# A change to a kernel

A Trainium2 kernel in raw Bass. Each change is traced through the code before it is run; then its result is given, and at the end why.

## The inputs

From the reference program:

~~~python
D_MODEL = 2048
BATCH = 1
SEQ = 256
DEPTH = 2
CHUNK = 64
N_A_LAYERS = DEPTH // 2
N_B_LAYERS = DEPTH - N_A_LAYERS
HG_KDIM = 128
HG_HEADS = D_MODEL // HG_KDIM
HG_VDIM = D_MODEL // HG_HEADS
HG_FDIM = HG_HEADS * HG_KDIM
HG_BLOCK = CHUNK // 4
FOX_HDIM = 128
FOX_HEADS = D_MODEL // FOX_HDIM
Q_BLOCK = 128
FORGET_BIAS_INIT = 2.0
EPS = 1e-6
DEPTH_2 = 1
RNN_WIDTH = D_MODEL
RNN_BLOCKS = 16
CONV_WIDTH = 4
RG_C = 8.0
N_HEADS = 16
HEAD_DIM = D_MODEL // N_HEADS
KV_RANK = 512
IDX_HEADS = 16
IDX_DIM = 64
TOPK_MAX = 256
PEER_HEADS = 8
PEER_KEYS = 128
PEER_EXPERTS = PEER_KEYS * PEER_KEYS
PEER_QDIM = 256
PEER_TOPK = 16
PEER_CHUNK = 128
SPLITS = (RNN_WIDTH, N_HEADS * HEAD_DIM, KV_RANK, IDX_HEADS * IDX_DIM, IDX_DIM, IDX_HEADS, D_MODEL, D_MODEL)
IN_WIDTH = sum(SPLITS)
_drawn_inputs = setup_inputs
def setup_inputs(seed=0):
    out = dict(first_inputs(seed))
    for name, value in second_inputs(seed + 1).items():
        if name != "x":
            out[name + "_2"] = value
    return out
def setup_inputs(seed=0):
    import zlib
    import numpy as np
    out = dict(_drawn_inputs(seed))
    spreads = {}
    factors = {'k_norm_w': 3.372,
     'b_q_norm_w': 3.721,
     'b_out_norm_w': 2.962,
     'rg_ba_2': 19.397,
     'rg_bx_2': 11.483,
     'kv_norm_g_2': 4.129,
     'idx_ln_g_2': 3.333,
     'idx_ln_b_2': 5.631,
     'conv_b_2': 3.027,
     'norm_ffn_g_2': 3.403}
    for name, (base, spread) in spreads.items():
        noise = np.random.default_rng([zlib.crc32(name.encode()), seed]).standard_normal(out[name].shape)
        drawn = base * np.exp(spread * noise) if base else spread * noise
        out[name] = __import__('jax').numpy.asarray(drawn.astype(out[name].dtype))
    for name, factor in factors.items():
        out[name] = (out[name] * factor).astype(out[name].dtype)
    return out
~~~

## The kernel

This version passes the check below. Parts that the changes do not touch are left out, as marked.

~~~python
from contextlib import ExitStack
import concourse.bass as bass
from concourse import mybir
ALU = mybir.AluOpType
ACT = mybir.ActivationFunctionType
AX = mybir.AxisListType
F32 = mybir.dt.float32
F32R = mybir.dt.float32r
I32 = mybir.dt.int32
U32 = mybir.dt.uint32
ds = bass.ds
P = 128
D = 2048
T = 256
KC = D // P
NT = T // P
# ... lines 17 to 19 left out
W2 = 2 * T
EPS = 1e-6
HD_SCALE = float(P) ** -0.5
# ... lines 23 to 29 left out
IDX_DIM = 64
TOPK = min(256, T // 4)
RG_C = 8.0
# ... lines 33 to 56 stand in the diff
SPLIT_AT = {"A": 0, "F": 8, "C": 24, "Q": 32}
MIX_AT = {"A": 0, "F": PAIRS, "C": 2 * PAIRS}
def past_zero(value):
    return not isinstance(value, int) or value > 0
# ... lines 61 to 67 stand in the diff
            return stack.enter_context(nc.sbuf_tensor(name, shape, dt))
        def sem(name):
            return ctx.enter_context(nc.semaphore(name))
        def sb(name, shape, dt=F32):
            return sb_in(ctx, name, shape, dt)
# ... lines 73 to 81 stand in the diff
        ones = sb("ones", [P, P])
        eps = sb("eps", [P, 1])
        lb = sb("lb", [P, KC])
        omlb = sb("omlb", [P, KC])
        rg_c = sb("rg_c", [P, KC])
        qw = sb("qw", [P, 1])
# ... lines 88 to 97 stand in the diff
        lo_ready = sem("lo_ready")
        mm_done = sem("mm_done")
        pool_passed = sem("pool_passed")
        sp_passed = sem("sp_passed")
        params_in = sem("params_in")
        bias_in = sem("bias_in")
        x_in = sem("x_in")
        consts_ready = sem("consts_ready")
        lb_e_ready = sem("lb_e_ready")
# ... lines 107 to 119 left out
        def per_stage(stage, names):
            return {n: sem(f"{stage}_{n}") for n in names.split()}
# ... lines 122 to 126 left out
        sX = per_stage("X", "ckv_read csq_ready css_done crs_ready ckv_ready kw_ready kc_ready krs_ready "
                            "kn_ready kt_done kt_ready qi_ready rel_done relu_ready relu_used")
# ... lines 129 to 139 stand in the diff
        q_a = sb_in(m, "q_a", [P, W2])
        QL = [sb_in(m, f"QL{n}", [P, W2]) for n in range(LEVELS + 1)]
        KL = [sb_in(m, f"KL{n}", [P, W2]) for n in range(LEVELS + 1)]
        TL = [sb_in(m, f"TL{n}", [P, W2 >> n]) for n in range(LEVELS)]
        lmask = sb_in(m, "lmask", [P, LEVELS, P // 2])
        AT = sb_in(m, "AT", [P, 2 * NT, P])
# ... lines 146 to 216 left out
        nmax_c = sb_in(m, "nmax_c", [P, 4])
# ... lines 218 to 263 stand in the diff
            return t[:, ds(j, n), :].rearrange("p k t -> p (k t)")
# ... lines 265 to 270 left out
        def _(eng):
            def load(i, c, src):
                if past_zero(unit(i, c, 2, 2 - 2 * RAW)):
                    eng.wait_ge(lo_ready, unit(i, c, 2, 2 - 2 * RAW))
                    eng.sem_inc(sp_passed, 1)
                eng.dma_start(raw[:, c % RAW, :], src).then_inc(w_loaded[c % RAW], 16)
            def one(w, n):
                return w[ds(n, 1)].rearrange("o p n -> p (o n)")
            def pairs(stage, sources, more=None):
                def body(i):
                    for r, (w, at) in enumerate(sources):
                        for j in range(2):
                            load(i, BASE[stage] + 2 * r + j, one(w, i * 2 + (at + j)))
                        if r == 1 and more is not None:
                            more(i)
# ... lines 286 to 303 left out
            def small(i):
# ... lines 305 to 309 left out
                for j in range(2):
                    eng.dma_start(uk[:, j], w_uk[ds(i * 2 + j, 1)].rearrange("h (c p) d -> p (h c) d", p=P)).then_inc(sC["small_in"], 16)
                    eng.dma_start(uv[:, :, j], w_uv[ds(i * 2 + j, 1)].rearrange("h (c p) d -> p (h c) d", p=P)).then_inc(sC["small_in"], 16)
                for dst, src in ((wa, rg_wa), (wx, rg_wx)):
                    eng.dma_start(dst[:, :, :], src[ds(i * 2, 2)].rearrange("n c d -> c n d")).then_inc(sC["small_in"], 16)
            pairs("C", [(w_in_c, 0), (w_in_c, HEADS), (w_in_c, 2 * HEADS), (w_in_c, 3 * HEADS)], small)
            row("OC", w_out_c, KC)
# ... lines 317 to 329 stand in the diff
            eng.memset(eps[:, :], EPS)
# ... lines 331 to 334 left out
            eng.affine_select(out=ident[:, :], in_=ident[:, :], pattern=[[-1, P]], compare_op=ALU.not_equal, fill=1.0,
                              base=0, channel_multiplier=1)
# ... lines 337 to 339 left out
            for l in range(LEVELS):
                h, nb = 1 << l, P >> (l + 1)
                v = lmask[:, l, :].rearrange("p (b r) -> p b r", r=h)
                eng.affine_select(out=v, in_=v, pattern=[[-2 * h, nb], [0, h]], compare_op=ALU.is_ge, fill=0.0,
                                  base=0, channel_multiplier=1)
            eng.drain()
            for l in range(LEVELS):
                h, nb = 1 << l, P >> (l + 1)
                v = lmask[:, l, :].rearrange("p (b r) -> p b r", r=h)
# ... lines 349 to 355 stand in the diff
                    k = slice(half * KC // 2, (half + 1) * KC // 2)
                    eng.wait_ge(hi_ready, i * (2 * RAW) + (2 * c + half + 1))
                    eng.tensor_tensor(wl[c % 2][:, k, :], raw[:, c % RAW, :].rearrange("p (k n) -> p k n", k=KC)[:, k, :],
                                      wh[c % 2][:, k, :].bitcast(F32), ALU.subtract).then_inc(lo_ready, 1)
            with eng.Fori(0, ALL_UNITS // RAW) as i:
                for c in range(RAW):
# ... lines 362 to 398 stand in the diff
                h_, l_ = wh[c % 2], wl[c % 2]
                for half in range(2):
                    eng.wait_ge(lo_ready, unit(i, c, 2, half + 1))
                    for k in range(half * KC // 2, (half + 1) * KC // 2):
                        if fresh is not None and k % 2 == 0:
                            eng.wait_ge(fresh[0], fresh[1] + k // 2 + 1)
                        eng.matmul(out, h_[:, k, :], high[:, k, :], start=(k == 0), stop=False)
                        eng.matmul(out, h_[:, k, :], low[:, k, :], start=False, stop=False)
                        last = eng.matmul(out, l_[:, k, :], high[:, k, :], start=False, stop=(k == KC - 1))
                    last.then_inc(mm_done, 1)
# ... lines 409 to 411 left out
            def product_tok(i, c, out, high, low, n=P, fresh=None):
                h_, l_ = wh[c % 2], wl[c % 2]
                for half in range(2):
                    eng.wait_ge(lo_ready, unit(i, c, 2, half + 1))
                    for k in range(half * KC // 2, (half + 1) * KC // 2):
                        if fresh is not None and k % 2 == 0:
                            eng.wait_ge(fresh[0], fresh[1] + k // 2 + 1)
                        for t in range(NT):
                            tt = slice(t * P, (t + 1) * P)
                            eng.matmul(out[t], high[:, k, tt], h_[:, k, 0:n], start=(k == 0 and t == 0), stop=False,
                                       skip_group_check=True)
                            eng.matmul(out[t], high[:, k, tt], l_[:, k, 0:n], start=False, stop=False, skip_group_check=True)
                            last = eng.matmul(out[t], low[:, k, tt], h_[:, k, 0:n], start=False, stop=(k == KC - 1),
                                              skip_group_check=True)
# ... lines 426 to 687 left out
            out_projection("OC", "C", "Q")
# ... lines 689 to 704 stand in the diff
                    eng.wait_ge(s["kt_ready"], 1)
                if past_zero(g - 1):
                    eng.wait_ge(s["sc_ready"], g - 1)
# ... lines 708 to 711 left out
                last.then_inc(s["sc_done"], 1)
            for g in range(PEER_HEADS):
                if past_zero(g - 3):
                    eng.wait_ge(s["qp_ready"], g - 3)
                for j in range(2):
                    product(0, BASE["Q"] + 2 * g + j, B[g % 4][:, j * T:(j + 1) * T], hh, hl,
                            (hl_ready, SPLIT_AT["Q"]) if g == 0 and j == 0 else None)
# ... lines 719 to 742 stand in the diff
                eng.activation(out, src, ACT.Ln, bias=eps[0:out.shape[0], 0:1], scale=scale)
                eng.drain()
                return eng.activation(out, out, ACT.Exp, scale=-0.5)
            def high_part(i, c):
                eng.wait_ge(w_loaded[c % RAW], i * (PER_PAIR // RAW * 16) + (c // RAW + 1) * 16)
                for half in range(2):
                    k = slice(half * KC // 2, (half + 1) * KC // 2)
                    if past_zero(unit(i, c, 2, half - 3)):
                        eng.wait_ge(mm_done, unit(i, c, 2, half - 3))
                    eng.activation(wh[c % 2][:, k, :], raw[:, c % RAW, :].rearrange("p (k n) -> p k n", k=KC)[:, k, :],
                                   ACT.Copy).then_inc(hi_ready, 1)
# ... lines 754 to 943 left out
            for g in range(4):
# ... lines 945 to 947 left out
                eng.activation(qi[:, g % 2, :], B[3 if g % 2 == 0 else 0][:, :], ACT.Copy,
                               scale=float(IDX_DIM) ** -0.5).then_inc(s["qi_ready"], 1)
# ... lines 950 to 953 left out
            def c_body(i, first):
# ... lines 955 to 963 left out
                eng.activation(qT_c[:, :, :].rearrange("p h t -> p (h t)"), B[1][:, :], ACT.Copy,
                               scale=HD_SCALE).then_inc(s["q_ready"], 1)
# ... lines 966 to 1000 left out
            out_stage("OC", "Q")
# ... lines 1002 to 1017 stand in the diff
                eng.activation(qp[:, g % 2, :, :].rearrange("p n t -> p (n t)"), B[g % 4][:, :], ACT.Copy).then_inc(s["qp_ready"], 1)
            def keep_scores(g):
                eng.wait_ge(s["sc_done"], g + 1)
                eng.activation(S12[:, :, g, :], B[4 + g % 2][:, :].rearrange("p (t n) -> p t n", t=NT), ACT.Copy).then_inc(s["sc_ready"], 1)
            for g in range(PEER_HEADS):
# ... lines 1023 to 1061 stand in the diff
                eng.wait_ge(rstd_ready, NORM_AT[name] + 1)
                for n, (dst, high, weight) in enumerate(outs):
# ... lines 1064 to 1090 left out
            lam = prm[:, PRM["lam"]:PRM["lam"] + KC]
# ... lines 1092 to 1129 left out
            def decays(i):
# ... lines 1131 to 1141 left out
                for l in range(LEVELS):
# ... lines 1143 to 1145 left out
                    k0_, k1_ = halves(KL[l][:, :], h), halves(KL[l + 1][:, :], h)
# ... lines 1147 to 1354 left out
            outputs_low("C", PAIRS - 1, 1)
# ... lines 1356 to 1367 stand in the diff
                    eng.max(vals[n][:, 0:8], src[n])
                eng.drain()
                for n in range(len(src)):
                    eng.max_index(inds[n][:, 0:8], vals[n][:, 0:8], src[n])
                    eng.match_replace(scratch[n], vals[n][:, 0:8], src[n], TAKEN)
                eng.drain()
                for n in range(len(src)):
                    eng.max(vals[n][:, 8:16], scratch[n])
                eng.drain()
# ... lines 1377 to 1389 stand in the diff
                    eng.tensor_copy(work[n][:, :], S12[:, tile, ds(h, 1), n * P:(n + 1) * P].rearrange("p o k -> p (o k)"))
                eng.drain()
# ... lines 1392 to 1414 stand in the diff
                eng.tensor_copy(gsum[:, 0, :], t_[:, :, 0])
                eng.drain()
                eng.tensor_tensor(t_, t_, gsum[:, 0, :].unsqueeze(2).broadcast_to(k), ALU.subtract).then_inc(s["sub_ready"], 1)
                eng.wait_ge(s["gexp_ready"], tile + 1)
                eng.tensor_reduce(gsum[:, 0, :], t_, AX.X, ALU.add)
                eng.drain()
                eng.reciprocal(gsum[:, 1, :], gsum[:, 0, :])
# ... lines 1422 to 1471 stand in the diff
    from concourse.bass_utils import run_bass_kernel_spmd
# ... lines 1473 to 1477 left out
    def wide(v):
        return np.reshape(v, (KC, P)).T
# ... lines 1480 to 1486 stand in the diff
    i_q = 2 * D + KV_RANK
    i_k = i_q + IDX_HEADS * IDX_DIM
    i_g = i_k + IDX_DIM + IDX_HEADS
    arrays = {
# ... lines 1491 to 1496 left out
        "w_latent": units(w_c[:, 2 * D:i_q]), "w_ikey": units(w_c[:, i_k:i_g]), "w_iquery": units(w_c[:, i_q:i_k]),
# ... lines 1498 to 1510 stand in the diff
~~~

## The check

Each version is built for the chip and then run in the instruction-level simulator with its race detector on. The run must end, and the outputs must be finite and agree with the reference within bounds. A version can fail by a data race, a semaphore race, a deadlock, NaN or inf, wrong values, a read of memory that it has not written, or a refusal by the build. The simulator fills memory that was never written with NaN and refuses most reads of bytes that still belong to an earlier tile. The race detector takes semaphore waits and drains, with what follows from them, as order. Queue order serves between TensorE's matmuls and transposes, except in the row-tile case below; on another engine it does not order a compute instruction's write after an earlier compute instruction's read, whatever the distance. It also counts as data races, when nothing orders them, two engines on one PSUM bank and 32-partition quadrant, reads included; two matmuls from different row tiles of one tiling mode into one bank and quadrant; and two Pool instructions in which different Q7 cores both read or both write the same 16 partitions, the cores being counted from each operand's start partition. A wait on an engine's compute instruction covers its earlier compute instructions. Most reads of SBUF or PSUM bytes last written under another tensor's name are refused, padding included.

## Change 1, to the kernel above

~~~diff
--- before.py
+++ after.py
@@ -33,24 +33,29 @@
 PEER_HEADS = 8
 PEER_TOPK = 16
 SLOTS_PER_TOKEN = PEER_HEADS * PEER_TOPK
-GB = 4
+BJ = 32
+BLOCKS = P // BJ
+TG = T // BJ
+FH = KC // 2
 PRM = {}
 for _n in ("a_norm", "a_lb", "a_onorm", "kv_norm", "b_norm", "b_onorm", "mix", "cw0", "cw1", "cw2", "cw3",
-           "cb", "ba", "bx", "lam", "ffn"):
+           "cb", "ba", "bx", "lam", "ffn", "fin"):
     PRM[_n] = len(PRM) * KC
-PRM["k_norm"] = 16 * KC
+PRM["k_norm"] = 17 * KC
 PRM["q_norm"] = PRM["k_norm"] + 1
 PRM["ckv"] = PRM["q_norm"] + 1
 PRM["idx_g"] = PRM["ckv"] + RC
 PRM["idx_b"] = PRM["idx_g"] + 1
 NPRM = PRM["idx_b"] + 1
-UNITS = {"A": 64, "OA": 16, "FG": 1, "F": 64, "OF": 16, "X": 13, "C": 64, "OC": 16, "Q": 16}
+UNITS = {"A": 64, "OA": 16, "FG": 1, "F": 64, "OF": 16, "X": 13, "C": 64, "OC": 16, "Q": 16,
+         "U0": 32, "U1": 32, "V0": 32, "U2": 32, "V1": 32, "U3": 32, "V2": 32, "V3": 32}
 BASE = {}
 _n = 0
 for _k, _v in UNITS.items():
     BASE[_k] = _n
     _n += _v
 ALL_UNITS = _n
+PEER_ORDER = [(_k[0], int(_k[1])) for _k in UNITS if _k[0] in "UV"]
 PER_PAIR = 8
 RAW = 4
 NORM_AT = {"A": 0, "F": 1, "C": 2, "Q": 3}
@@ -61,7 +66,7 @@
 def unit(i, c, per_unit, more):
     return i * (PER_PAIR * per_unit) + (c * per_unit + more)
 def program(nc, x_fm, prm_h, f_bias_h, w_in_a, w_out_a, w_fgate, w_kv, w_in_b, w_out_b, w_latent, w_ikey, w_iquery, w_in_c,
-            rg_wa, rg_wx, w_uk, w_uv, w_out_c, w_q, keys1, keys2, peer_u, peer_v, g_ffn, g_fin, out):
+            rg_wa, rg_wx, w_uk, w_uv, w_out_c, w_q, keys1, keys2, peer_u, peer_v, out):
     ctx = ExitStack()
     with ctx:
         def sb_in(stack, name, shape, dt=F32):
@@ -73,9 +78,8 @@
         xT = sb("xT", [P, KC, T])
         hh = sb("hh", [P, KC, T], F32R)
         hl = sb("hl", [P, KC, T], F32R)
-        oT = sb("oT", [P, KC, T])
         raw = sb("raw", [P, RAW, KC * P])
-        iota16 = sb("iota16", [P, PEER_TOPK])
+        iota = sb("iota", [P, P])
         prm = sb("prm", [P, NPRM])
         fbias = sb("fbias", [HEADS, 1])
         ident = sb("ident", [P, P])
@@ -88,10 +92,11 @@
         sp = sb("sp", [P, 8, KC])
         tri = sb("tri", [P, SC])
         rstd = sb("rstd", [P, T])
-        sq = sb("sq", [P, 2, W2])
-        wsets = ExitStack()
-        wh = [sb_in(wsets, f"wh{n}", [P, KC, P], F32R) for n in range(2)]
-        wl = [sb_in(wsets, f"wl{n}", [P, KC, P], F32R) for n in range(2)]
+        wh = [sb(f"wh{n}", [P, KC, P], F32R) for n in range(2)]
+        wl = [sb(f"wl{n}", [P, KC, P], F32R) for n in range(2)]
+        layers = ExitStack()
+        oT = sb_in(layers, "oT", [P, KC, T])
+        sq = sb_in(layers, "sq", [P, 2, W2])
         B = [ctx.enter_context(nc.psum_tensor(f"bank{b}", [P, 512], F32)) for b in range(8)]
         w_loaded = [sem(f"w_loaded{s}") for s in range(RAW)]
         hi_ready = sem("hi_ready")
@@ -129,11 +134,9 @@
         sC = per_stage("C", "small_in xr_read xc_ready rg_done ri_read la_ready ex_ready prod_ready root_ready q_ready "
                             "kv_done kT_ready v_ready rsig_ready asig_ready mix_ready s_done nmax_ready e_done "
                             "p_ready pt_done pt_ready o_done o_read")
-        sQ = per_stage("Q", "keys_in kt_done kt_ready xtr_done xtok_ready g_in tss_ready trs_ready htok_ready "
-                            "qp_ready sc_done sc_ready idx0_ready idx1_ready sub_ready gexp_ready z_ready "
-                            "g_ready diag_ready idx_u_copied idx_v_copied dots_done acc_done fss_ready frs_ready fin_ready stored")
-        u_loaded = [sem(f"u_loaded{b}") for b in range(GB)]
-        v_loaded = [sem(f"v_loaded{b}") for b in range(GB)]
+        sQ = per_stage("Q", "keys_in kt_done kt_ready qp_ready sc_done sc_ready sub_ready gexp_ready routed rt_done "
+                            "ghi_ready slots_ready z_read pairs_ready g_done gated ah_ready al_ready x_added "
+                            "zsq_ready zss_done zrs_ready y_ready stored")
         m = ExitStack()
         f0 = sb_in(m, "f0", [P, W2])
         k0 = sb_in(m, "k0", [P, W2])
@@ -218,46 +221,44 @@
         rsum_c = sb_in(m, "rsum_c", [P, 4])
         rinv_c = sb_in(m, "rinv_c", [P, 4])
         m.close()
-        wsets.close()
+        layers.close()
         m = ExitStack()
-        vrows = sb_in(m, "vrows", [P, GB, D])
-        x_tok = sb_in(m, "x_tok", [P, NT, D])
-        h_tok = sb_in(m, "h_tok", [P, NT, D])
-        keys = sb_in(m, "keys", [P, 2, P])
-        keysT = sb_in(m, "keysT", [P, 2, P])
-        gffn = sb_in(m, "gffn", [P, D])
-        gfin = sb_in(m, "gfin", [P, D])
-        tstat = sb_in(m, "tstat", [P, 4, NT])
-        qp = sb_in(m, "qp", [P, 2, 2, T])
-        work = [sb_in(m, f"work{n}", [P, P]) for n in range(2)]
-        rest = [sb_in(m, f"rest{n}", [P, P]) for n in range(2)]
-        vtop = sb_in(m, "vtop", [P, 2, PEER_TOPK])
-        itop = sb_in(m, "itop", [P, 2, PEER_TOPK], U32)
-        itopf = sb_in(m, "itopf", [P, 2, PEER_TOPK])
-        cand = sb_in(m, "cand", [P, PEER_TOPK * PEER_TOPK])
-        cand2 = sb_in(m, "cand2", [P, PEER_TOPK * PEER_TOPK])
-        ctop = sb_in(m, "ctop", [P, PEER_TOPK])
-        cpos = sb_in(m, "cpos", [P, PEER_TOPK], U32)
-        cab = sb_in(m, "cab", [P, 2, PEER_TOPK], U32)
-        cabf = sb_in(m, "cabf", [P, 2, PEER_TOPK])
-        onehot = sb_in(m, "onehot", [P, 2, PEER_TOPK, PEER_TOPK])
-        epart = sb_in(m, "epart", [P, 2, PEER_TOPK])
-        tops = sb_in(m, "tops", [P, NT, PEER_HEADS, PEER_TOPK])
-        gsum = sb_in(m, "gsum", [P, 2, PEER_HEADS])
-        expert = sb_in(m, "expert", [P, NT, SLOTS_PER_TOKEN], I32)
-        idx_u = sb_in(m, "idx_u", [P, GB], I32)
-        idx_v = sb_in(m, "idx_v", [P, GB], I32)
-        z4 = sb_in(m, "z4", [P, GB])
-        g4 = sb_in(m, "g4", [P, GB])
-        act4 = sb_in(m, "act4", [P, GB])
-        diag = sb_in(m, "diag", [P, GB, P])
-        fss = sb_in(m, "fss", [P, 8])
+        act = sb_in(m, "act", [P, 1, BJ, T])
+        r = ExitStack()
+        S12 = sb_in(r, "S12", [P, NT, PEER_HEADS, 2 * P])
+        keys = sb_in(r, "keys", [P, 2, P])
+        keysT = sb_in(r, "keysT", [P, 2, P])
+        qp = sb_in(r, "qp", [P, 2, 2, T])
+        work = [sb_in(r, f"work{n}", [P, P]) for n in range(2)]
+        rest = [sb_in(r, f"rest{n}", [P, P]) for n in range(2)]
+        vtop = sb_in(r, "vtop", [P, 2, PEER_TOPK])
+        itop = sb_in(r, "itop", [P, 2, PEER_TOPK], U32)
+        itopf = sb_in(r, "itopf", [P, 2, PEER_TOPK])
+        epart = sb_in(r, "epart", [P, 2, PEER_TOPK])
+        cand = sb_in(r, "cand", [P, PEER_TOPK * PEER_TOPK])
+        ctop = sb_in(r, "ctop", [P, PEER_TOPK])
+        cpos = sb_in(r, "cpos", [P, PEER_TOPK], U32)
+        cab = sb_in(r, "cab", [P, 2, PEER_TOPK], U32)
+        cabf = sb_in(r, "cabf", [P, 2, PEER_TOPK])
+        onehot = sb_in(r, "onehot", [P, 2, PEER_TOPK, PEER_TOPK])
+        cand2 = onehot[:, 0].rearrange("p a b -> p (a b)")
+        tops = sb_in(r, "tops", [P, NT, PEER_HEADS, PEER_TOPK])
+        place = sb_in(r, "place", [P, NT, 2, SLOTS_PER_TOKEN])
+        gsum = sb_in(r, "gsum", [P, 2, PEER_HEADS])
+        r.close()
+        act_odd = sb_in(m, "act_odd", [P, 1, BJ, T])
+        acts = [act, act_odd]
+        slotT = sb_in(m, "slotT", [P, 2, T])
+        g_hi = sb_in(m, "g_hi", [P, T], F32R)
+        g_lo = sb_in(m, "g_lo", [P, T])
+        hot_a = [sb_in(m, f"hot_a{n}", [P, TG, P], F32R) for n in range(2)]
+        gate_hi = [sb_in(m, f"gate_hi{n}", [P, TG, BJ], F32R) for n in range(2)]
+        gate_lo = [sb_in(m, f"gate_lo{n}", [P, TG, BJ], F32R) for n in range(2)]
+        ah = [sb_in(m, f"ah{n}", [P, 2, T], F32R) for n in range(2)]
+        al = [sb_in(m, f"al{n}", [P, 2, T], F32R) for n in range(2)]
         m.close()
-        S12 = oT[:, :, :].rearrange("p (n h) t -> p n h t", n=NT)
-        sq_scr = xT[:, 0:8, :].rearrange("p k t -> p (k t)")
-        y_tok = [xT[:, 8 * n:8 * n + 8, :].rearrange("p k t -> p (k t)") for n in range(NT)]
-        ubuf = [raw[:, b, :] for b in range(GB)]
-        vbuf = [vrows[:, b, :] for b in range(GB)]
+        y = act[:, 0].rearrange("p (h j) t -> p h j t", h=2)[:, 0]
+        zsq = act[:, 0, 2 * FH:2 * FH + 4, :].rearrange("p (n k) t -> p n (k t)", n=2)
         def col(name, j):
             return prm[:, ds(j + PRM[name], 1)] if not isinstance(j, int) else prm[:, PRM[name] + j:PRM[name] + j + 1]
         def chunk(t, j, n=1):
@@ -317,13 +318,17 @@
             eng.wait_ge(mixed, MIX_AT["C"] + PAIRS)
             for n, k_ in enumerate((keys1, keys2)):
                 eng.dma_start(keys[:, n, :], k_).then_inc(sQ["keys_in"], 16)
-            eng.dma_start(gffn[:, :], g_ffn.broadcast_to([P, D])).then_inc(sQ["g_in"], 16)
-            eng.dma_start(gfin[:, :], g_fin.broadcast_to([P, D])).then_inc(sQ["g_in"], 16)
             row("Q", w_q, KC)
-            for tile in range(NT):
-                eng.wait_ge(sQ["fin_ready"], tile + 1)
-                eng.dma_start(out[tile * P:(tile + 1) * P, :], y_tok[tile]).then_inc(sQ["stored"], 16)
-            eng.wait_ge(sQ["stored"], 16 * NT)
+            def block_of(name, table, b):
+                with eng.Fori(0, BJ // PER_PAIR) as i:
+                    for c in range(PER_PAIR):
+                        load(i, BASE[f"{name}{b}"] + c, one(table, i * PER_PAIR + (b * BJ + c)))
+            for name, b in PEER_ORDER:
+                block_of(name, peer_u if name == "U" else peer_v, b)
+            for c in range(FH):
+                eng.wait_ge(sQ["y_ready"], c + 1)
+                eng.dma_start(out[:, 2 * c:2 * c + 2, :], y[:, 2 * c:2 * c + 2, :]).then_inc(sQ["stored"], 16)
+            eng.wait_ge(sQ["stored"], 16 * FH)
         @block.gpsimd
         def _(eng):
             eng.memset(ones[:, :], 1.0)
@@ -349,7 +354,7 @@
                 last = eng.affine_select(out=v, in_=v, pattern=[[2 * h, nb], [0, h]], compare_op=ALU.is_ge, fill=0.0,
                                          base=h - 1, channel_multiplier=-1)
             eng.drain().then_inc(consts_ready, 1)
-            eng.iota(iota16[:, :], pattern=[[1, PEER_TOPK]], base=0, channel_multiplier=0,
+            eng.iota(iota[:, :], pattern=[[1, P]], base=0, channel_multiplier=0,
                      allow_small_or_imprecise_dtypes=True).then_inc(consts_ready, 1)
             def low_part(i, c):
                 for half in range(2):
@@ -362,37 +367,6 @@
                     low_part(i, c)
             for c in range(ALL_UNITS % RAW):
                 low_part(ALL_UNITS // RAW, c)
-            eng.wait_ge(mm_done, 2 * ALL_UNITS)
-            def gather(idx, j, tile, table, bufs, used, copied, landed):
-                n = tile * (SLOTS_PER_TOKEN // GB) + j
-                for b in range(GB):
-                    if past_zero((n - 1) * GB + b + 1):
-                        eng.wait_ge(used, (n - 1) * GB + b + 1)
-                    eng.tensor_copy(idx[:, b:b + 1], expert[:, tile, ds(j * GB + b, 1)]).then_inc(copied, 1)
-                    eng.wait_ge(copied, n * GB + b + 1)
-                    eng.sem_inc(pool_passed, 1)
-                    eng.indirect_dma_start(out=bufs[b], out_offset=None, in_=table,
-                                           in_offset=bass.IndirectOffsetOnAxis(ap=idx[:, b:b + 1], axis=0)
-                                           ).then_inc(landed[b], 16)
-            def gather_u(tile, j):
-                gather(idx_u, j, tile, peer_u, ubuf, sQ["dots_done"], sQ["idx_u_copied"], u_loaded)
-            def gather_v(tile, j):
-                gather(idx_v, j, tile, peer_v, vbuf, sQ["acc_done"], sQ["idx_v_copied"], v_loaded)
-            turns = SLOTS_PER_TOKEN // GB
-            eng.wait_ge(sQ["idx0_ready"], PEER_HEADS)
-            gather_u(0, 0)
-            gather_u(0, 1)
-            gather_v(0, 0)
-            with eng.Fori(2, turns) as j:
-                gather_u(0, j)
-                gather_v(0, j - 1)
-            eng.wait_ge(sQ["idx1_ready"], PEER_HEADS)
-            gather_u(1, 0)
-            gather_v(0, turns - 1)
-            with eng.Fori(1, turns) as j:
-                gather_u(1, j)
-                gather_v(1, j - 1)
-            gather_v(1, turns - 1)
         @block.tensor
         def _(eng):
             def product(i, c, out, high, low, fresh=None):
@@ -689,16 +663,8 @@
             s = sQ
             eng.wait_ge(s["keys_in"], 32)
             for n in range(2):
-                last = eng.transpose(B[5][:, n * P:(n + 1) * P], keys[:, n, :], ident[:, :])
+                last = eng.transpose(B[6][:, n * P:(n + 1) * P], keys[:, n, :], ident[:, :])
             last.then_inc(s["kt_done"], 1)
-            for n in range(2 * 4):
-                t, quarter = n // 4, n % 4
-                b = 6 + n % 2
-                if past_zero(n - 1):
-                    eng.wait_ge(s["xtok_ready"], n - 1)
-                for c in range(4):
-                    last = eng.transpose(B[b][:, c * P:(c + 1) * P], xT[:, 4 * quarter + c, t * P:(t + 1) * P], ident[:, :])
-                last.then_inc(s["xtr_done"], 1)
             def key_scores(g):
                 eng.wait_ge(s["qp_ready"], g + 1)
                 if g == 0:
@@ -719,24 +685,73 @@
                 if g >= 1:
                     key_scores(g - 1)
             key_scores(PEER_HEADS - 1)
-            def accumulate(tile, j, final):
-                n = tile * (SLOTS_PER_TOKEN // GB) + j
-                for b in range(GB):
-                    eng.wait_ge(s["diag_ready"], n * GB + b + 1)
-                    eng.wait_ge(v_loaded[b], (n + 1) * 16)
-                    for c in range(4):
-                        last = eng.matmul(B[4 * tile + c][:, :], diag[:, b, :], vbuf[b][:, c * 512:(c + 1) * 512],
-                                          start=False, stop=(final and b == GB - 1), skip_group_check=True)
-                    last.then_inc(s["acc_done"], 1)
-            eng.wait_ge(s["xtok_ready"], 8)
-            eng.wait_ge(s["sc_ready"], PEER_HEADS)
-            for tile in range(NT):
-                for c in range(4):
-                    eng.matmul(B[4 * tile + c][:, :], ident[:, :], x_tok[:, tile, c * 512:(c + 1) * 512],
-                               start=True, stop=False, skip_group_check=True)
-                with eng.Fori(0, SLOTS_PER_TOKEN // GB - 1) as j:
-                    accumulate(tile, j, False)
-                accumulate(tile, SLOTS_PER_TOKEN // GB - 1, True)
+            def spread(b, i, c):
+                n = i * PER_PAIR + (b * BJ + c)
+                eng.wait_ge(s["pairs_ready"], n + 1)
+                if past_zero(n - 1):
+                    eng.wait_ge(s["gated"], n - 1)
+                for t in range(TG):
+                    o = B[6 + c % 2][:, t * BJ:(t + 1) * BJ]
+                    eng.matmul(o, hot_a[c % 2][:, t, :], gate_hi[c % 2][:, t, :], start=True, stop=False)
+                    last = eng.matmul(o, hot_a[c % 2][:, t, :], gate_lo[c % 2][:, t, :], start=False, stop=True)
+                last.then_inc(s["g_done"], 1)
+            def dots(b, i, c):
+                n = i * PER_PAIR + (b * BJ + c)
+                if past_zero(n - 1):
+                    eng.wait_ge(s["z_read"], n - 1)
+                product(i, BASE[f"U{b}"] + c, B[4 + c % 2][:, 0:T], hh, hl)
+            def u_block(b):
+                def body(i):
+                    for c in range(PER_PAIR):
+                        if b == 0 and c < 2 and isinstance(i, int):
+                            eng.wait_ge(s["sc_ready"], PEER_HEADS - 1 + c)
+                        dots(b, i, c)
+                        if b >= 1:
+                            spread(b - 1, i, c)
+                body(0)
+                with eng.Fori(1, BJ // PER_PAIR) as i:
+                    body(i)
+            def v_block(b):
+                with eng.Fori(0, 2) as f:
+                    for c in range(BJ // 2):
+                        k0_ = BASE[f"V{b}"] + c
+                        eng.wait_ge(s["al_ready"], f * (BJ // 2) + (b * BJ + c + 1))
+                        for j in range(2):
+                            eng.wait_ge(lo_ready, unit(f * 2, k0_, 2, j + 1))
+                            for k in range(FH):
+                                if c == 0 and j == 0 and k % 2 == 0 and b >= 1:
+                                    eng.wait_ge(s["x_added"], f * 4 + (8 * b - 4 + k // 2 + 1))
+                                o = B[k // 2][:, (k % 2) * T:(k % 2 + 1) * T]
+                                h_, l_ = wh[k0_ % 2][:, j * FH + k, :], wl[k0_ % 2][:, j * FH + k, :]
+                                final = c == BJ // 2 - 1 and j == 1
+                                eng.matmul(o, h_, ah[c % 2][:, j, :], start=(c == 0 and j == 0 and k % 2 == 0), stop=False,
+                                           skip_group_check=True)
+                                eng.matmul(o, h_, al[c % 2][:, j, :], start=False, stop=False, skip_group_check=True)
+                                last = eng.matmul(o, l_, ah[c % 2][:, j, :], start=False, stop=final, skip_group_check=True)
+                            last.then_inc(mm_done, 1)
+                        if b == BLOCKS - 2:
+                            spread(BLOCKS - 1, f * 2, c)
+            u_block(0)
+            eng.wait_ge(s["routed"], 1)
+            for t in range(NT):
+                for n in range(2):
+                    eng.transpose(B[6 + t][:, n * P:(n + 1) * P], place[:, t, n, :], ident[:, :])
+                last = eng.transpose(B[6 + t][:, 2 * P:3 * P], tops[:, t].rearrange("p h k -> p (h k)"), ident[:, :])
+            last.then_inc(s["rt_done"], 1)
+            eng.wait_ge(s["slots_ready"], 1)
+            u_block(1)
+            v_block(0)
+            u_block(2)
+            v_block(1)
+            u_block(3)
+            v_block(2)
+            v_block(3)
+            for g in range(FH):
+                eng.wait_ge(s["zsq_ready"], g + 1)
+                for c in range(2):
+                    last = eng.matmul(B[4][:, 0:T], ones[:, :], zsq[:, g % 2, c * T:(c + 1) * T],
+                                      start=(g == 0 and c == 0), stop=(g == FH - 1 and c == 1))
+                last.then_inc(s["zss_done"], 1)
         @block.scalar
         def _(eng):
             def rsqrt(out, src, scale):
@@ -1002,16 +1017,10 @@
             stream_norm("Q", [hh])
             s = sQ
             eng.wait_ge(s["kt_done"], 1)
-            eng.activation(keysT[:, :, :].rearrange("p n k -> p (n k)"), B[5][:, 0:2 * P], ACT.Copy).then_inc(s["kt_ready"], 1)
-            for n in range(8):
-                t, quarter = n // 4, n % 4
-                eng.wait_ge(s["xtr_done"], n + 1)
-                eng.activation(x_tok[:, t, quarter * 512:(quarter + 1) * 512], B[6 + n % 2][:, :], ACT.Copy).then_inc(s["xtok_ready"], 1)
-            eng.drain()
+            eng.activation(keysT[:, :, :].rearrange("p n k -> p (n k)"), B[6][:, 0:2 * P], ACT.Copy).then_inc(s["kt_ready"], 1)
             def evacuate(g):
-                for c in (2 * g + 2, 2 * g + 3):
-                    if c < UNITS["Q"]:
-                        high_part(0, BASE["Q"] + c)
+                high_part(0, BASE["Q"] + 2 * g + 2)
+                high_part(0, BASE["Q"] + 2 * g + 3)
                 eng.wait_ge(mm_done, 2 * (BASE["Q"] + 2 * g + 2))
                 if past_zero(g - 1):
                     eng.wait_ge(s["sc_done"], g - 1)
@@ -1023,39 +1032,58 @@
                 evacuate(g)
                 if g >= 1:
                     keep_scores(g - 1)
-                if g < NT:
-                    eng.activation(sq_scr, x_tok[:, g, :], ACT.Square, accum_out=tstat[:, 0, g:g + 1])
-                    eng.drain()
-                    rsqrt(tstat[:, 1, g:g + 1], tstat[:, 0, g:g + 1], 1.0 / D).then_inc(s["trs_ready"], 1)
             keep_scores(PEER_HEADS - 1)
             def gate_exp(tile):
                 eng.wait_ge(s["sub_ready"], tile + 1)
                 t_ = tops[:, tile].rearrange("p h k -> p (h k)")
                 eng.activation(t_, t_, ACT.Exp).then_inc(s["gexp_ready"], 1)
-            def gelu(tile, j):
-                n = tile * (SLOTS_PER_TOKEN // GB) + j
-                eng.wait_ge(s["z_ready"], n + 1)
-                eng.activation(g4[:, :], z4[:, :], ACT.Gelu).then_inc(s["g_ready"], 1)
+            def gelus(b, i):
+                for c in range(PER_PAIR):
+                    high_part(i, BASE[f"U{b}"] + c + 2)
+                    eng.wait_ge(mm_done, unit(i, BASE[f"U{b}"] + c, 2, 2))
+                    eng.activation(acts[b % 2][:, 0, ds(i * PER_PAIR + c, 1), :].rearrange("p o t -> p (o t)"),
+                                   B[4 + c % 2][:, 0:T], ACT.Gelu).then_inc(s["z_read"], 1)
+            def act_high(b, f, c):
+                eng.wait_ge(mm_done, unit(f * 2, BASE[f"V{b}"] + c, 2, -2))
+                eng.activation(ah[c % 2][:, :, :], acts[b % 2][:, 0, 2 * c:2 * c + 2, :], ACT.Copy).then_inc(s["ah_ready"], 1)
+            def v_highs(b):
+                eng.wait_ge(s["gated"], (b + 1) * BJ)
+                def half(f, highs):
+                    act_high(b, f, 0)
+                    act_high(b, f, 1)
+                    for c in range(BJ // 2):
+                        if c < highs:
+                            high_part(f * 2, BASE[f"V{b}"] + c + 2)
+                        if c < BJ // 2 - 2:
+                            act_high(b, f, c + 2)
+                if b < BLOCKS - 1:
+                    with eng.Fori(0, 2) as f:
+                        half(f, BJ // 2)
+                else:
+                    half(0, BJ // 2)
+                    half(1, BJ // 2 - 2)
+            with eng.Fori(0, 3) as i:
+                gelus(0, i)
             gate_exp(0)
-            with eng.Fori(0, PEER_HEADS) as j:
-                gelu(0, j)
             gate_exp(1)
-            with eng.Fori(PEER_HEADS, SLOTS_PER_TOKEN // GB) as j:
-                gelu(0, j)
-            def final_norm(tile):
-                eng.wait_ge(s["acc_done"], (tile + 1) * SLOTS_PER_TOKEN)
-                for c in range(4):
-                    eng.activation(x_tok[:, tile, c * 512:(c + 1) * 512], B[4 * tile + c][:, :], ACT.Square,
-                                   accum_out=fss[:, 4 * tile + c:4 * tile + c + 1])
-                eng.drain().then_inc(s["fss_ready"], 1)
-                eng.wait_ge(s["tss_ready"], tile + 1)
-                rsqrt(tstat[:, 3, tile:tile + 1], tstat[:, 2, tile:tile + 1], 1.0 / D).then_inc(s["frs_ready"], 1)
-            gelu(1, 0)
-            gelu(1, 1)
-            final_norm(0)
-            with eng.Fori(2, SLOTS_PER_TOKEN // GB) as j:
-                gelu(1, j)
-            final_norm(1)
+            gelus(0, 3)
+            eng.wait_ge(s["rt_done"], 1)
+            for t in range(NT):
+                last = eng.activation(g_hi[:, t * P:(t + 1) * P], B[6 + t][:, 2 * P:3 * P], ACT.Copy)
+            last.then_inc(s["ghi_ready"], 1)
+            for name, b in PEER_ORDER[1:]:
+                if name == "U":
+                    with eng.Fori(0, BJ // PER_PAIR) as i:
+                        gelus(b, i)
+                else:
+                    v_highs(b)
+            for g in range(FH):
+                eng.wait_ge(s["x_added"], 8 * BLOCKS - 8 + g + 1)
+                if past_zero(g - 1):
+                    eng.wait_ge(s["zss_done"], g - 1)
+                eng.activation(zsq[:, g % 2, :], chunk(xT, 2 * g, 2), ACT.Square).then_inc(s["zsq_ready"], 1)
+            eng.wait_ge(s["zss_done"], FH)
+            rsqrt(rstd[:, :], B[4][:, 0:T], 1.0 / D).then_inc(s["zrs_ready"], 1)
         @block.vector
         def _(eng):
             def stream_norm(name, outs):
@@ -1356,12 +1384,6 @@
             add_to_stream("OC", "Q")
             stream_norm("Q", [(hl, hh, "ffn")])
             s = sQ
-            eng.wait_ge(s["g_in"], 32)
-            for t in range(NT):
-                eng.wait_ge(s["trs_ready"], t + 1)
-                last = eng.scalar_tensor_tensor(out=h_tok[:, t, :], in0=x_tok[:, t, :], scalar=tstat[:, 1, t:t + 1], in1=gffn[:, :],
-                                                op0=ALU.mult, op1=ALU.mult)
-            eng.drain()
             eng.wait_ge(consts_ready, 2)
             def top16(vals, inds, src, scratch):
                 for n in range(len(src)):
@@ -1377,13 +1399,20 @@
                 for n in range(len(src)):
                     eng.max_index(inds[n][:, 8:16], vals[n][:, 8:16], scratch[n])
                 eng.drain()
-            def pick(n, table, where):
+            def pick(tables, wheres, outs):
                 k = [P, PEER_TOPK, PEER_TOPK]
-                eng.tensor_tensor(onehot[:, n], where.unsqueeze(2).broadcast_to(k), iota16[:, :].unsqueeze(1).broadcast_to(k), ALU.is_equal)
-                eng.drain()
-                eng.tensor_tensor(onehot[:, n], onehot[:, n], table.unsqueeze(1).broadcast_to(k), ALU.mult)
-                eng.drain()
-                eng.tensor_reduce(epart[:, n, :], onehot[:, n], AX.X, ALU.add)
+                for n in range(2):
+                    eng.tensor_tensor(onehot[:, n], wheres[n].unsqueeze(2).broadcast_to(k),
+                                      iota[:, 0:PEER_TOPK].unsqueeze(1).broadcast_to(k), ALU.is_equal)
+                eng.drain()
+                for n in range(2):
+                    eng.tensor_tensor(onehot[:, n], onehot[:, n], tables[n].unsqueeze(1).broadcast_to(k), ALU.mult)
+                eng.drain()
+                for n in range(2):
+                    eng.tensor_reduce(epart[:, n, :], onehot[:, n], AX.X, ALU.add)
+                eng.drain()
+                for n in range(2):
+                    eng.tensor_copy(outs[n], epart[:, n, :])
             def route(tile, h):
                 eng.wait_ge(s["sc_ready"], h + 1)
                 for n in range(2):
@@ -1392,23 +1421,20 @@
                 top16([vtop[:, 0, :], vtop[:, 1, :]], [itop[:, 0, :], itop[:, 1, :]], [work[0][:, :], work[1][:, :]],
                       [rest[0][:, :], rest[1][:, :]])
                 k = [P, PEER_TOPK, PEER_TOPK]
-                eng.tensor_scalar(itopf[:, 0, :], itop[:, 0, :], float(P), None, ALU.mult)
-                eng.tensor_copy(itopf[:, 1, :], itop[:, 1, :])
+                eng.tensor_copy(itopf[:, :, :], itop[:, :, :])
                 eng.tensor_tensor(cand[:, :].rearrange("p (a b) -> p a b", a=PEER_TOPK), vtop[:, 0, :].unsqueeze(2).broadcast_to(k),
                                   vtop[:, 1, :].unsqueeze(1).broadcast_to(k), ALU.add)
                 eng.drain()
-                top16([ctop[:, :]], [cpos[:, :]], [cand[:, :]], [cand2[:, :]])
+                top16([ctop[:, :]], [cpos[:, :]], [cand[:, :]], [cand2])
                 eng.tensor_scalar(cab[:, 0, :], cpos[:, :], 4, None, ALU.logical_shift_right)
                 eng.tensor_scalar(cab[:, 1, :], cpos[:, :], PEER_TOPK - 1, None, ALU.bitwise_and)
                 eng.drain()
                 eng.tensor_copy(cabf[:, :, :], cab[:, :, :])
                 eng.drain()
-                for n in range(2):
-                    pick(n, itopf[:, n, :], cabf[:, n, :])
-                eng.drain()
-                eng.tensor_tensor(expert[:, tile, ds(h * PEER_TOPK, PEER_TOPK)], epart[:, 0, :], epart[:, 1, :], ALU.add)
+                pick([itopf[:, n, :] for n in range(2)], [cabf[:, n, :] for n in range(2)],
+                     [place[:, tile, n, ds(h * PEER_TOPK, PEER_TOPK)] for n in range(2)])
                 eng.tensor_copy(tops[:, tile, ds(h, 1), :].rearrange("p o k -> p (o k)"), ctop[:, :])
-                eng.drain().then_inc(s["idx0_ready"] if tile == 0 else s["idx1_ready"], 1)
+                eng.drain()
             def gates(tile):
                 k = [P, PEER_HEADS, PEER_TOPK]
                 t_ = tops[:, tile]
@@ -1422,50 +1448,91 @@
                 eng.drain()
                 eng.tensor_tensor(t_, t_, gsum[:, 1, :].unsqueeze(2).broadcast_to(k), ALU.mult)
                 eng.drain()
-            def dots(tile, j):
-                n = tile * (SLOTS_PER_TOKEN // GB) + j
-                for b in range(GB):
-                    eng.wait_ge(u_loaded[b], (n + 1) * 16)
-                    if b == 0:
-                        if past_zero(n):
-                            eng.wait_ge(s["g_ready"], n)
-                    eng.tensor_tensor_reduce(out=ubuf[b], in0=ubuf[b], in1=h_tok[:, tile, :], scale=1.0, scalar=0.0,
-                                             op0=ALU.mult, op1=ALU.add, accum_out=z4[:, b:b + 1]).then_inc(s["dots_done"], 1)
-                eng.drain().then_inc(s["z_ready"], 1)
-                eng.wait_ge(s["g_ready"], n + 1)
-                eng.tensor_tensor(act4[:, :], g4[:, :], tops[:, tile].rearrange("p h k -> p (h k)")[:, ds(j * GB, GB)], ALU.mult)
-                eng.drain()
-                for b in range(GB):
-                    if past_zero((n - 1) * GB + b + 1):
-                        eng.wait_ge(s["acc_done"], (n - 1) * GB + b + 1)
-                    eng.tensor_scalar(diag[:, b, :], ident[:, :], act4[:, b:b + 1], None, ALU.mult).then_inc(s["diag_ready"], 1)
+            def pair_rows(b, i, c):
+                n, p_ = i * PER_PAIR + (b * BJ + c), c % 2
+                if past_zero(n - 1):
+                    eng.wait_ge(s["g_done"], n - 1)
+                tt = ds(i * (PER_PAIR * TG) + c * TG, TG)
+                ka, kb = [P, TG, P], [P, TG, BJ]
+                eng.tensor_tensor(gate_lo[p_][:, :, :], slotT[:, 1, tt].unsqueeze(2).broadcast_to(kb),
+                                  iota[:, b * BJ:(b + 1) * BJ].unsqueeze(1).broadcast_to(kb), ALU.is_equal)
+                eng.tensor_tensor(hot_a[p_][:, :, :], slotT[:, 0, tt].unsqueeze(2).broadcast_to(ka),
+                                  iota[:, :].unsqueeze(1).broadcast_to(ka), ALU.is_equal)
+                eng.drain()
+                one_b = gate_lo[p_][:, :, :].bitcast(F32)
+                eng.tensor_tensor(gate_hi[p_][:, :, :], one_b, g_hi[:, tt].bitcast(F32).unsqueeze(2).broadcast_to(kb), ALU.mult)
+                eng.drain()
+                eng.tensor_tensor(gate_lo[p_][:, :, :], one_b, g_lo[:, tt].unsqueeze(2).broadcast_to(kb),
+                                  ALU.mult).then_inc(s["pairs_ready"], 1)
+            def gate(b, i, c):
+                n = i * PER_PAIR + (b * BJ + c)
+                eng.wait_ge(s["g_done"], n + 1)
+                part = acts[b % 2][:, 0, :, ds(i * (PER_PAIR * TG) + c * TG, TG)]
+                eng.tensor_tensor(part, B[6 + c % 2][:, 0:TG * BJ].rearrange("p (t b) -> p b t", b=BJ), part,
+                                  ALU.mult).then_inc(s["gated"], 1)
+            def gate_turns(b):
+                eng.wait_ge(s["z_read"], (b + 1) * BJ)
+                last_turn = BJ // PER_PAIR - 1
+                with eng.Fori(0, last_turn) as i:
+                    for c in range(PER_PAIR):
+                        gate(b, i, c)
+                        pair_rows(b, i, c + 2)
+                for c in range(PER_PAIR):
+                    gate(b, last_turn, c)
+                    if c < PER_PAIR - 2:
+                        pair_rows(b, last_turn, c + 2)
+                    elif b < BLOCKS - 1:
+                        pair_rows(b + 1, 0, c + 2 - PER_PAIR)
+            def act_low(b, f, c):
+                eng.wait_ge(s["ah_ready"], f * (BJ // 2) + (b * BJ + c + 1))
+                eng.tensor_tensor(al[c % 2][:, :, :], acts[b % 2][:, 0, 2 * c:2 * c + 2, :], ah[c % 2][:, :, :].bitcast(F32),
+                                  ALU.subtract).then_inc(s["al_ready"], 1)
+            def add_experts(b, f):
+                eng.wait_ge(mm_done, unit(f * 2, BASE[f"V{b}"] + BJ // 2 - 1, 2, 2))
+                for n in range(4):
+                    c_ = chunk(xT, f * FH + 2 * n, 2)
+                    eng.tensor_tensor(c_, B[n][:, :], c_, ALU.add).then_inc(s["x_added"], 1)
+            def v_turns(b):
+                with eng.Fori(0, 2) as f:
+                    for c in range(BJ // 2):
+                        act_low(b, f, c)
+                    add_experts(b, f)
             with eng.Fori(0, PEER_HEADS) as h:
                 route(0, h)
             gates(0)
-            dots(0, 0)
-            route(1, 0)
-            with eng.Fori(1, PEER_HEADS) as j:
-                dots(0, j)
-                route(1, j)
+            with eng.Fori(0, PEER_HEADS) as h:
+                route(1, h)
             gates(1)
-            with eng.Fori(PEER_HEADS, SLOTS_PER_TOKEN // GB) as j:
-                dots(0, j)
-            def finish(tile, dst):
-                eng.wait_ge(s["fss_ready"], tile + 1)
-                eng.tensor_reduce(tstat[:, 2, tile:tile + 1], fss[:, 4 * tile:4 * tile + 4], AX.X, ALU.add).then_inc(s["tss_ready"], 1)
-                eng.wait_ge(s["frs_ready"], tile + 1)
-                for c in range(4):
-                    a = slice(c * 512, (c + 1) * 512)
-                    last = eng.scalar_tensor_tensor(out=dst[:, a], in0=B[4 * tile + c][:, :], scalar=tstat[:, 3, tile:tile + 1],
-                                                    in1=gfin[:, a], op0=ALU.mult, op1=ALU.mult)
-                last.then_inc(s["fin_ready"], 1)
-            dots(1, 0)
-            dots(1, 1)
-            finish(0, y_tok[0])
-            with eng.Fori(2, SLOTS_PER_TOKEN // GB) as j:
-                dots(1, j)
-            eng.drain()
-            finish(1, y_tok[1])
+            eng.drain().then_inc(s["routed"], 1)
+            eng.wait_ge(s["ghi_ready"], 1)
+            for t in range(NT):
+                tt = slice(t * P, (t + 1) * P)
+                eng.tensor_copy(slotT[:, :, tt], B[6 + t][:, 0:2 * P].rearrange("p (n k) -> p n k", n=2))
+                eng.tensor_tensor(g_lo[:, tt], B[6 + t][:, 2 * P:3 * P], g_hi[:, tt].bitcast(F32), ALU.subtract)
+            eng.drain().then_inc(s["slots_ready"], 1)
+            pair_rows(0, 0, 0)
+            pair_rows(0, 0, 1)
+            gate_turns(0)
+            v_turns(0)
+            gate_turns(1)
+            v_turns(1)
+            gate_turns(2)
+            b = BLOCKS - 2
+            eng.wait_ge(s["z_read"], BLOCKS * BJ)
+            for f in range(2):
+                for c in range(BJ // 2):
+                    act_low(b, f, c)
+                    gate(b + 1, 0, f * (BJ // 2) + c)
+                    if f * (BJ // 2) + c + 2 < BJ:
+                        pair_rows(b + 1, 0, f * (BJ // 2) + c + 2)
+                add_experts(b, f)
+            v_turns(3)
+            eng.wait_ge(s["zrs_ready"], 1)
+            for g in range(FH):
+                for c in (2 * g, 2 * g + 1):
+                    last = eng.scalar_tensor_tensor(out=y[:, c, :], in0=xT[:, c, :], scalar=col("fin", c), in1=rstd[:, :],
+                                                    op0=ALU.mult, op1=ALU.mult)
+                last.then_inc(s["y_ready"], 1)
 def kernel(**inputs):
     import numpy as np
     import concourse.bacc as bacc
@@ -1480,7 +1547,7 @@
     pack = [wide(a[n][0]) for n in ("a_norm_w", "a_lb_logits", "a_out_norm_w")]
     pack += [wide(a["kv_norm_w"]), wide(a["b_norm_w"][0]), wide(a["b_out_norm_w"][0]), wide(a["norm_mix_g_2"][0])]
     pack += [wide(a["conv_w_2"][0, n]) for n in range(4)]
-    pack += [wide(a[n][0]) for n in ("conv_b_2", "rg_ba_2", "rg_bx_2", "rg_lambda_2", "norm_ffn_g_2")]
+    pack += [wide(a[n][0]) for n in ("conv_b_2", "rg_ba_2", "rg_bx_2", "rg_lambda_2", "norm_ffn_g_2")] + [wide(a["norm_final_g_2"])]
     pack += [a["k_norm_w"].reshape(P, 1), a["b_q_norm_w"].reshape(P, 1), a["kv_norm_g_2"].reshape(RC, P).T]
     pack += [np.concatenate([a[n][0], a[n][0]]).reshape(P, 1) for n in ("idx_ln_g_2", "idx_ln_b_2")]
     w_c = a["w_in_2"][0]
@@ -1498,13 +1565,14 @@
         "w_in_c": np.concatenate([units(w_c[:, c:c + D]) for c in (0, D, i_g, i_g + D)]),
         "rg_wa": a["rg_wa_2"][0], "rg_wx": a["rg_wx_2"][0],
         "w_uk": a["w_uk_2"][0], "w_uv": a["w_uv_2"][0], "w_out_c": units(a["w_o_2"][0]), "w_q": units(a["peer_wq_2"][0]),
-        "keys1": a["peer_keys1_2"][0], "keys2": a["peer_keys2_2"][0], "peer_u": a["peer_u_2"][0], "peer_v": a["peer_v_2"][0],
-        "g_ffn": a["norm_ffn_g_2"], "g_fin": a["norm_final_g_2"].reshape(1, D),
+        "keys1": a["peer_keys1_2"][0], "keys2": a["peer_keys2_2"][0],
+        "peer_u": a["peer_u_2"][0].reshape(P, P, KC, P).transpose(1, 3, 2, 0).reshape(P, P, KC * P),
+        "peer_v": a["peer_v_2"][0].reshape(P, BLOCKS, BJ // 2, 2, 2, D // 2).transpose(1, 4, 2, 0, 3, 5).reshape(P, P, D),
     }
     arrays = {k: np.ascontiguousarray(v) for k, v in arrays.items()}
     nc = bacc.Bacc("TRN2", target_bir_lowering=False, num_devices=1)
     aps = {k: nc.dram_tensor(k, v.shape, F32, kind="ExternalInput").ap() for k, v in arrays.items()}
-    out = nc.dram_tensor("out", (T, D), F32, kind="ExternalOutput").ap()
+    out = nc.dram_tensor("out", (P, KC, T), F32, kind="ExternalOutput").ap()
     program(nc, out=out, **aps)
     r = run_bass_kernel_spmd(nc, [arrays], core_ids=[0])
-    return r.results[0]["out"].reshape(1, T, D)
+    return r.results[0]["out"].transpose(2, 1, 0).reshape(1, T, D)
~~~

### Trace

1. Hunks in order.
- Constants: `GB` goes; `BJ` = 32, `BLOCKS` = 4, `TG` = 8, `FH` = 8 arrive; `fin` joins `PRM`; eight 32-unit weight stages join `UNITS`.
- Buffers: `oT` and `sq` move into `layers`; `wh`/`wl` become permanent; `iota` is 128 wide; `act`, region `r`, then `act_odd`, `slotT`, `g_hi`, `g_lo`, `hot_a`, `gate_*`, `ah`, `al`.
- SP: blocks of U/V weights are loaded and `y` stored. Pool: gathers removed.
- TensorE: keys transposed into `B[6]`; `dots` in B4/B5, `spread` in B6/B7, `v_block` in B0-B3, the norm sum in B4.
- ScalarE: `gelus`, `act_high`, `v_highs`, final squares. VectorE: `pick`, `pair_rows`, `gate`, `act_low`, `add_experts`, final scaling.
- Host: the expert tables are relaid and the output is transposed.

2. Space. Large permanent buffers: xT, hh, hl 49152 bytes, raw 32768, wh/wl 32768, together 114688. Small ones: ones, ident, iota 1536; prm 280·4 = 1120; rstd 1024; sp 512; tri 384·4 = 1536; the rest under 350. That is about 6000. Final region: act and act_odd 65536, slotT 2048, g_hi and g_lo 2048, hot_a 8192, four gate tiles 4096, ah/al 8192, together 90112. The sum is about 210800, under the about 208 KiB the Trainium skill's SBUF page gives as usable. Region `r` is near 31 KiB and lies under act_odd. The layer phase grows by only 512 bytes; its total cannot be formed.

3. Unit arithmetic. The units before U0 sum to 270, which is even and 2 mod 4; each later stage adds 32, so `c % 2` and `c % RAW` agree on all engines. ALL_UNITS = 526: Pool runs 131 turns of four plus two. `evacuate(7)` prepares Q+16 and Q+17, which are U0 units 0 and 1. `gelus` stays two units ahead, ending with the next stage's first two. V3 takes 16 then 14 highs, exactly the end. Weight production and use match.

4. Are the relaid tables right? `peer_u` becomes (b, p, kc, a): unit b gives lhsT [p, a], so `B` holds [a, T]. `peer_v` becomes (block, f, cc, a, j, d): unit block·32+f·16+cc, columns j·1024+k·128. `h_[:, j*FH+k]` with `ah[:, j]` sums over a for key b = 32·block+2c+j, landing in feature chunk 8f+k, where `add_experts` adds it. They agree.

5. Banks at the start of the expert phase. The keys in `B[6]` are read before `kt_ready`. U0 unit 0 writes B4 after `sc_ready` 7 (scores g=6 lay in B4), unit 1 writes B5 after 8. From unit 2 the wait is `z_read` n-1: n=2 waits 1, n=40 waits 39, n=127 waits 126. `routed` precedes the transposes into B6/B7; VectorE reads them after `ghi_ready`, and `spread` starts after `slots_ready`. No two engines share a bank here.

6. Overlay of `r` by act_odd. S12, work and onehot are last used by VectorE before `routed`; place and tops are last read by the TensorE transposes before `rt_done`. ScalarE waits `rt_done` before g_hi and `gelus(1)`. VectorE writes slotT only after `ghi_ready`. Each new tensor is written under its own name before its first read, and these waits order the reuse. The keys DMA lands in former stage-C bytes after `mixed`; where that is incremented is left out.

7. `pair_rows` and `spread`. n=0 and 1 run without a wait; n=2 waits `g_done` 1, which is the spread that used slot 0; n=127 waits 126. gate_lo is written, drained, read, drained, then overwritten in place. `spread` waits `gated` n-1, the reader of the same bank two turns back. For 8 tokens it starts and closes a group per 32 columns; a later start clears only bits in the bank, by the Trainium skill's PSUM page, and every earlier group is already complete. The data stay.

8. In `v_block`, does f=1 of V0 overwrite B0-B3 while `add_experts(0, 0)` reads, since the `x_added` wait has `b >= 1`? The first f=1 matmul waits `al_ready` ≥ 17. That increment is `act_low(0,1,0)`, issued after all four adds, and a wait on it covers them. For b=1, f=0 the wait asks 5..8, the V0 f=1 adds. Start is set at even k only; odd k finds bits clear and overwrites. The sums are correct.

9. xT is added to repeatedly by VectorE with no drain in `add_experts`. For V1 f=0, TensorE waits `x_added`, and `mm_done` from those matmuls is what VectorE waits on before adding again. The chain orders the earlier write.

10. ah/al reuse. `act_high` for c waits all units through c-2; that completion includes al of c-2, hence VectorE's read of ah. `act_low` follows `ah_ready`. `gelus(2)` overwrites act only after U2 unit 0, behind all V0 matmuls; `gelus(3)` on act_odd is behind V1 likewise. `act_high` waits `gated` (b+1)·32, so it sees gated values.

11. Deadlock? During U0, ScalarE does 24 gelus, then `gate_exp`, needing routing, which needs only scores. U1 with `gate_turns(0)`, V0 with `v_turns(0)`, U2 with `gate_turns(1)`, V1, U3 with `gate_turns(2)` match on all engines. V2: unit c, then spread 96+c; VectorE runs `act_low` c, gate c, then pair_rows c+2 waiting that same spread. The last is n=127, and V3 waits `gated` 128, which is reached.

12. Routing. cand2 aliases onehot, but `top16` ends in a drain before `pick`, and the last reduce is drained before the next route. place keeps the two key numbers apart, no longer scaled by 128, matching the two one-hot comparisons against iota.

13. Final norm. `x_added` 24+g+1 is V3's add for chunks 2g, 2g+1: g=0 waits 25, g=7 waits 32. zsq uses rows 16-19 of act, y rows 0-15, both free after V2. B4 was last read by gelus, ahead of `zsq_ready` on ScalarE. y follows `zrs_ready`, each store follows `y_ready`, and the host transpose restores (T, D). `fin` is packed at index 16, and `k_norm` starts at 17·KC.

14. Weighing: no fault is found in the printed lines. The riskiest new access is TensorE's restart of B0-B3 at f=1 in V0, closed by `eng.wait_ge(s["al_ready"], f * (BJ // 2) + (b * BJ + c + 1))`. Remaining doubt is the layer-phase space total and the left-out stage-C lines beneath the keys DMA. The forecast is a pass.

Verdict before the run: it passes the check (chance of passing: 80 in 100).

### Result

The version passed the check.

## Why change 1 passed

A near version failed with a data race:

~~~text
PsumBankConflict: PSUM bank conflict (core 0): PE WRITE(bank4) and the earlier Activation READ(bank4) both use PSUM bank 4, partitions 0-31, and nothing orders them: the earlier instruction is Activation instruction #1051 and engine PE is only synchronized with Activation instructions through #1050.
Prior Instruction I-18885 : ACT Activation wait:S[Q_sc_done]>=7 out=[dt.float32@S12_set+1536:[[4096, 128], [2048, 2], [1, 256]]] in=[dt.float32@bank4_set:[[512, 128], [1, 512]], 0, 1, 0] func=ActivationFunctionType.Copy  update:S[Q_sc_ready]++1
[cut]
~~~

From that version to this one (the hunks that bear on the fault; 4 others are left out):

~~~diff
--- before.py
+++ after.py
@@ -704,10 +704,10 @@
                 def body(i):
                     for c in range(PER_PAIR):
+                        if b == 0 and c < 2 and isinstance(i, int):
+                            eng.wait_ge(s["sc_ready"], PEER_HEADS - 1 + c)
                         dots(b, i, c)
                         if b >= 1:
                             spread(b - 1, i, c)
                 body(0)
-                if b == 0:
-                    eng.wait_ge(s["sc_ready"], PEER_HEADS)
                 with eng.Fori(1, BJ // PER_PAIR) as i:
                     body(i)
~~~

The tightest place is the first expert product. In U0, `B[4 + c % 2]` puts unit 0 in bank 4 and unit 1 in bank 5. `keep_scores(6)` reads bank 4 and `keep_scores(7)` reads bank 5, and both are among ScalarE's last score copies. `key_scores(7)` waits only for `sc_ready` 6 and, through `qp_ready`, for the copy in `evacuate(7)`, which ScalarE issues just before `keep_scores(6)`.

The near version ran `body(0)` first and put `eng.wait_ge(s["sc_ready"], PEER_HEADS)` after it. Its message names the ScalarE half of the pair: the copy that waits `Q_sc_done` 7 and writes S12 at 1536 = 6·256, so g = 6. PE is synchronised only through #1050, likely the `evacuate(7)` copy, and the read is #1051. The PE write is likely U0 unit 0.

Here `if b == 0 and c < 2 and isinstance(i, int):` makes unit 0 wait for `sc_ready` 7 and unit 1 for 8. The rule that decides it comes from the check's text and the message: two engines on one bank and quadrant with nothing ordering them conflict. The Trainium skill's PSUM page says the same of the chip, where the near version could collide (not run).

The trace in hindsight. The forecast was right. Step 5 decided it: "unit 0 writes B4 after `sc_ready` 7 (scores g=6 lay in B4), unit 1 writes B5 after 8" is the very order that the near version lacked. Step 14 ranked the restart of B0-B3 as riskiest; its closing line is correct, though the near version broke elsewhere.



Step 2 left the layer-phase space total open. Step 6 left open the stage-C lines beneath the keys DMA. The pass settles both for the build and the simulator.

To carry over. When a new stage takes over PSUM banks that the previous stage rotated through, check that its first product into each bank waits for that bank's own last reader; a wait placed after the first trip comes too late.
